# A change to a kernel

A Trainium2 kernel in Tile. Each change is traced through the code before it is run; then its result is given, and at the end why.

## The inputs

From the reference program:

~~~python
D_MODEL = 1024
BATCH = 1
SEQ = 1024
DEPTH = 1
NSA_HEADS = 8
NSA_KV_GROUPS = 2
NSA_HEAD_DIM = 64
CMP_BLOCK = 32
CMP_STRIDE = 16
CMP_HIDDEN = 128
SEL_BLOCK = 64
SEL_TOPK = 8
WINDOW = 512
Q_BLOCK = 128
GLA_HEADS = 4
GLA_DK = 64
GLA_DV = 128
GLA_CHUNK = 64
GLA_LOWRANK = 16
GLA_TAU = 16.0
D_FF = 2816
EPS = 1e-6
NEG_INF = -1e30
FORCE = 1e9
NSA_Q_W = NSA_HEADS * NSA_HEAD_DIM
NSA_KV_W = NSA_KV_GROUPS * NSA_HEAD_DIM
GLA_K_W = GLA_HEADS * GLA_DK
GLA_V_W = GLA_HEADS * GLA_DV
D_MIX = NSA_Q_W + GLA_V_W
IN_SPLITS = (NSA_Q_W, NSA_KV_W, NSA_KV_W, NSA_KV_W, NSA_KV_W, NSA_KV_W, NSA_KV_W, NSA_HEADS * 3, GLA_K_W, GLA_K_W, GLA_V_W, GLA_V_W, GLA_LOWRANK)
D_IN_PROJ = sum(IN_SPLITS)
kernel_name = 'nsa_gla_macaron_hybrid'
_drawn_inputs = setup_inputs
def setup_inputs(seed: int = 0) -> dict:
    key = jax.random.key(seed)
    ks = jax.random.split(key, 24)
    f32 = jnp.float32
    def nrm(k, shape, scale):
        return jax.random.normal(k, shape, f32) * scale
    def gain(k, n):
        return 1.0 + 0.02 * jax.random.normal(k, (DEPTH, n), f32)
    L = DEPTH
    return {
        'x': nrm(ks[0], (BATCH, SEQ, D_MODEL), 1.0),
        'ffn1_norm': gain(ks[1], D_MODEL),
        'ffn1_w_gate': nrm(ks[2], (L, D_MODEL, D_FF), D_MODEL ** -0.5),
        'ffn1_w_up': nrm(ks[3], (L, D_MODEL, D_FF), D_MODEL ** -0.5),
        'ffn1_w_down': nrm(ks[4], (L, D_FF, D_MODEL), D_FF ** -0.5),
        'mix_norm': gain(ks[5], D_MODEL),
        'w_in': nrm(ks[6], (L, D_MODEL, D_IN_PROJ), D_MODEL ** -0.5),
        'nsa_pe_k': nrm(ks[7], (L, CMP_BLOCK, NSA_HEAD_DIM), 0.02),
        'nsa_w1_k': nrm(ks[8], (L, CMP_BLOCK * NSA_HEAD_DIM, CMP_HIDDEN), (CMP_BLOCK * NSA_HEAD_DIM) ** -0.5),
        'nsa_w2_k': nrm(ks[9], (L, CMP_HIDDEN, NSA_HEAD_DIM), CMP_HIDDEN ** -0.5),
        'nsa_pe_v': nrm(ks[10], (L, CMP_BLOCK, NSA_HEAD_DIM), 0.02),
        'nsa_w1_v': nrm(ks[11], (L, CMP_BLOCK * NSA_HEAD_DIM, CMP_HIDDEN), (CMP_BLOCK * NSA_HEAD_DIM) ** -0.5),
        'nsa_w2_v': nrm(ks[12], (L, CMP_HIDDEN, NSA_HEAD_DIM), CMP_HIDDEN ** -0.5),
        'gla_w_a2': nrm(ks[13], (L, GLA_LOWRANK, GLA_K_W), GLA_LOWRANK ** -0.5),
        'gla_b_a': nrm(ks[14], (L, GLA_K_W), 0.1),
        'gla_norm': gain(ks[15], GLA_DV),
        'w_out': nrm(ks[16], (L, D_MIX, D_MODEL), D_MIX ** -0.5),
        'ffn2_norm': gain(ks[17], D_MODEL),
        'ffn2_w_gate': nrm(ks[18], (L, D_MODEL, D_FF), D_MODEL ** -0.5),
        'ffn2_w_up': nrm(ks[19], (L, D_MODEL, D_FF), D_MODEL ** -0.5),
        'ffn2_w_down': nrm(ks[20], (L, D_FF, D_MODEL), D_FF ** -0.5),
        'final_norm': 1.0 + 0.02 * jax.random.normal(ks[21], (D_MODEL,), f32),
    }
def setup_inputs(seed=0):
    import zlib
    import numpy as np
    out = dict(_drawn_inputs(seed))
    spreads = {}
    factors = {'ffn1_norm': 5.148,
     'mix_norm': 3.223,
     'nsa_pe_k': 200.0,
     'nsa_pe_v': 200.0,
     'gla_b_a': 3.404,
     'gla_norm': 21.069,
     'ffn2_norm': 29.276,
     'final_norm': 20.714}
    for name, (base, spread) in spreads.items():
        noise = np.random.default_rng([zlib.crc32(name.encode()), seed]).standard_normal(out[name].shape)
        drawn = base * np.exp(spread * noise) if base else spread * noise
        out[name] = __import__('jax').numpy.asarray(drawn.astype(out[name].dtype))
    for name, factor in factors.items():
        out[name] = (out[name] * factor).astype(out[name].dtype)
    return out
~~~

## The kernel

This version passes the check below. Parts that the changes do not touch are left out, as marked.

~~~python
from contextlib import ExitStack
import concourse.bass as bass
import concourse.tile as tile
from concourse import mybir
F32 = mybir.dt.float32
R32 = mybir.dt.float32r
BF = mybir.dt.bfloat16
I32 = mybir.dt.int32
AF = mybir.ActivationFunctionType
OP = mybir.AluOpType
AX = mybir.AxisListType
PSUM = bass.MemoryType.PSUM
D = 1024
T = 1024
# ... lines 15 to 21 left out
SCR = (3, 0)
# ... lines 23 to 25 left out
PRE, APART, DELAY, QUAD, LA, LB, LC, LD, SD, SE, AHEAD, QM, PA, PB, Y1, Y2, TB, CD, CE, CF, YY, WF, NY = 2, 8, 8, 2, 1, 2, 2, 3, 0, 2, 3, 0, 6, 6, 3, 1, 3, 0, 0, 0, 8, 5, 0
# ... lines 27 to 30 left out
class Layer:
    def __init__(self, ctx, tc, ins, out, dbg):
# ... lines 33 to 42 left out
        self.nt = pool("nt", 2)
# ... lines 44 to 52 left out
    def tick(self, n=1):
        for _ in range(n):
# ... lines 55 to 59 left out
            elif self.side:
                self.turn = True
                try:
                    next(self.side[0])
                except StopIteration:
                    self.side.pop(0)
# ... lines 66 to 70 left out
    def weight(self, i):
# ... lines 72 to 74 left out
        if any(w is self.wtile[i] for w, _ in self.wrest):
# ... lines 76 to 87 left out
    def open_slots(self, n, kind, side="left"):
        stack = ExitStack()
        new = []
        for i in range(n):
            pool = stack.enter_context(self.tc.tile_pool(name=f"{kind}{len(self.stacks)}_{i}", bufs=1, side=side))
# ... lines 93 to 95 left out
    def close_slots(self):
        stack, old = self.stacks.pop()
# ... lines 98 to 102 left out
    def take(self, kinds, name, dt=R32, shape=(128, 2, 512)):
# ... lines 104 to 110 left out
        raise ValueError(f"no slot for {name}")
    def free(self, *tiles):
        for t in tiles:
            self.vacant.append(self.home.pop(id(t))[1])
    def home_of(self, t):
        return self.home.get(id(t))
    def pairs(self, j):
        if self.ring[j] is None:
            self.ring[j] = []
            for _ in range(2):
                s = next(s for s in self.vacant if s[1] == self.ringkind)
# ... lines 122 to 140 left out
    def split(self, hi, lo, src):
        self.nc.scalar.activation(hi, src, AF.Copy)
        self.nc.vector.tensor_tensor(lo, src, hi.bitcast(F32), OP.subtract)
# ... lines 144 to 156 left out
    def fetch(self, n=1):
        for _ in range(n):
# ... lines 159 to 167 left out
            for j in range(2):
                self.nc.scalar.activation(w[j][:, 0], self.wraw[i][:, j * 512:j * 512 + 512], AF.Copy)
# ... lines 170 to 177 left out
    def squares(self, st, x, ts, k, eng, first="acc"):
        nc = self.nc
        n = st["n"] = st.get("n", 0) + 1
        if n == 1 and "acc" in st:
            sq = st["acc"]
        elif n == 1 and first == "acc":
            sq = self.nt.tile([128, 512], F32, name="acc", bufs=1)
        else:
            sq = self.nt.tile([128, 512], F32, name=first if n == 1 else "sq")
        sq = sq[:, :ts.stop - ts.start]
        nc.scalar.activation(sq, x[:, k, ts], AF.Square)
        st.setdefault("sums", []).append(sq)
        if len(st["sums"]) > 2:
            acc, prev, _ = st["sums"]
            eng.tensor_tensor(acc, acc, prev, OP.add)
            del st["sums"][1]
    def total(self, st, eng):
        acc, last = st["sums"]
        eng.tensor_tensor(acc, acc, last, OP.add)
        st["sums"] = [acc]
    def rms(self, st, bank=3):
        nc = self.nc
        sums = st["sums"]
        nt = sums[0].shape[1] // 128
        ss = (self.one_bank(bank) if isinstance(bank, int) else bank[0])[:, :nt]
        for i, sq in enumerate(sums):
            for tt in range(nt):
                nc.tensor.matmul(ss[:, tt:tt + 1], sq[:, tt * 128:tt * 128 + 128], self.ones, start=(i == 0 and tt == 0),
                                 stop=(i == len(sums) - 1 and tt == nt - 1), skip_group_check=True)
        yield
        v = self.small.tile([128, 4], F32, name="v")[:, :nt]
        nc.vector.tensor_scalar(v, ss, 1.0 / D, EPS, op0=OP.mult, op1=OP.add)
        r = self.small.tile([128, 4], F32, name="r")
        nc.gpsimd.tensor_tensor(r[:, :nt], v, self.mhalf[:, :nt], OP.pow)
        yield
        yield
        st["rb"] = (self.one_bank(bank) if isinstance(bank, int) else bank[1])[:, :nt * 128]
        for tt in range(nt):
            nc.tensor.matmul(st["rb"][:, tt * 128:tt * 128 + 128], r[:, tt:tt + 1].to_broadcast([128, 128]),
                             self.ident, start=(tt == 0), stop=(tt == nt - 1), skip_group_check=True)
        yield
    def norm(self, st, x, h, which, half, bank=3, inplace=False, wait=0, pace=1):
# ... lines 220 to 222 left out
        for _ in range(1 + wait):
# ... lines 224 to 226 left out
    def normed(self, rb, x, h, which, half, inplace=False, pace=1):
# ... lines 228 to 230 left out
        for k in range(KT + 2):
            if k > 1:
                lows.pop(0)()
            if k < KT:
                hf = x[:, k, ts] if inplace else self.nt.tile([128, 512], F32, name="hf")
                nc.vector.scalar_tensor_tensor(hf, x[:, k, ts], self.gains[:, which, k:k + 1], rb,
                                               op0=OP.mult, op1=OP.mult)
                lows.append(self.halve(h[half][k], hf))
            for _ in range(int((k + 1) * pace) - int(k * pace)):
                yield
    def halve(self, t, src):
        self.nc.scalar.activation(t[:, 0], src, AF.Copy)
        return lambda: self.nc.vector.tensor_tensor(t[:, 1], src, t[:, 0].bitcast(F32), OP.subtract)
    def lift(self, x, h, which, half, k):
# ... lines 245 to 247 left out
        nc.scalar.activation(hi, xk, AF.Copy, scale=gain)
        nc.vector.scalar_tensor_tensor(h[half][k][:, 1], xk, gain, hi.bitcast(F32), op0=OP.mult, op1=OP.subtract)
    def combine(self, x, B, std, pace=1):
        nc = self.nc
        lo, hi = slice(0, 512), slice(512, T)
# ... lines 253 to 259 left out
        for k in range(4):
            minus(x[:, k, lo], x[:, k, hi], x[:, k, lo])
# ... lines 262 to 264 left out
            minus(x[:, k + 4, hi], x[:, k + 4, hi], x[:, k, lo])
            yield from step()
        lows = []
        for name, k0, ts in (("T2", 4, hi), ("T3", 0, hi), ("T1", 0, lo), ("T4", 4, lo)):
            while self.room("TA") < (5 if self.pos[0] >= 8 * std - 2 else 9):
                self.reserve = 4 * (self.pos[0] >= 8 * std)
                if lows:
                    lows.pop(0)()
                yield
            self.reserve = 0
            t = [self.take("TA", name) for _ in range(4)]
            for k in range(4):
                if name == "T4":
                    minus(x[:, 4 + k, lo], x[:, 4 + k, lo], x[:, 4 + k, hi])
                    yield from step()
                if len(lows) == 2:
                    lows.pop(0)()
# ... lines 282 to 284 left out
        while lows:
            lows.pop(0)()
            yield from step()
    def ffn(self, w, B, rb, std, late, load, raws, hooks):
        nc = self.nc
        S, V, G, W, X, Y, Z, Q, L = [], {}, [], {}, {}, {}, {}, {}, {}
# ... lines 291 to 295 left out
        def stock():
            if not S:
                S.extend(self.take("TA", "S", F32) for _ in range(2))
            return S
        def sums(f, what):
            g, u = raws[f]
            a11, a12, a21, a22 = g[:, :512], g[:, 512:], u[:, :512], u[:, 512:]
            if what:
                V[f] = [self.take("RTA", "v", F32) for _ in range(2)]
            (s1, s2), (s3, s4) = [[t[:, i] for i in range(2)] for t in V[f]]
            for o, p, q, op in ((s1, a21, a22, OP.add), (s2, s1, a11, OP.subtract), (s3, a11, a21, OP.subtract)) \
# ... lines 307 to 313 left out
        def ready(f, q, kinds):
# ... lines 315 to 320 left out
            nc.scalar.activation(t[:, 0], a, AF.Copy)
            def low():
# ... lines 323 to 325 left out
                if q == "A22":
                    self.free(raws.pop(f)[1])
# ... lines 328 to 334 left out
        def product(f, q, b, bank, first, last, post=None, keep=False):
            def mm():
                for _ in range(999):
# ... lines 338 to 346 left out
                if not keep:
                    self.free(W.pop((f, q)))
            seq.append(((f, q), lambda kinds: ready(f, q, kinds), mm, post))
        def extra():
            if not G:
                G.extend(self.take("TA", "g", F32) for _ in range(2))
# ... lines 353 to 357 left out
        def sums2(f, t0, t1):
            if f < HK:
                if f >= std:
                    send(bd[1][f], t0)
                t = self.nt.tile([128, 512], F32, name="sq")
# ... lines 363 to 366 left out
            k, l = f - HK, L.pop(f)
            t = self.nt.tile([128, 512], F32, name="sq")
# ... lines 369 to 378 left out
        def plain(f, half):
            def gate():
                z, u = Q.pop((f, half))
                scale = None if half else rb()
                t0 = L[f][:, 0] if half else extra()[1][:, f % 2]
                t = self.nt.tile([128, 512], F32, name="acc", bufs=1) if half else t0
                if scale is not None:
                    z, u, p = *[self.nt.tile([128, 512], F32, name=n) for n in ("hf", "sq")], (z, u)
# ... lines 387 to 390 left out
                nc.vector.scalar_tensor_tensor(t, t, 1.0, z, op0=OP.add, op1=OP.mult)
                nc.vector.tensor_tensor(t, t, u, OP.mult)
                if half:
                    sums2(f, t0, t)
                    self.free(L.pop(f))
# ... lines 396 to 405 left out
            for m in range(2):
                for i in range(2):
                    product(f, f"A{m + 1}{i + 1}", f"{kind}{i + 1}{half + 1}", lambda m=m: bank(m), i == 0, i == 1,
                            (lambda: todo.append([late if half == 0 else 1, gate])) if m and i else None, half == 0)
        def snap(dst, src):
            nc.scalar.activation(dst, src, AF.Copy)
        def strassen(f):
# ... lines 413 to 421 left out
            def p1():
                st["a"] = self.nt.tile([128, 512], F32, name="hf")
                snap(st["a"], X[f])
            def p2():
                a = st["a"]
                t = st["t"] = extra()[1][:, f % 2]
                nc.vector.tensor_tensor(a, Z.pop(f), a, OP.add)
                nc.scalar.activation(t, a, AF.Tanh, scale=0.5)
                todo.append([0, lambda: nc.vector.scalar_tensor_tensor(t, t, 1.0, a, op0=OP.add, op1=OP.mult)])
            def p6():
                snap(extra()[0][:, 0], X[f])
            def p5():
                snap(G[0][:, 1], X[f])
                todo.append([0, lambda: nc.vector.tensor_tensor(G[0][:, 1], Y[f], G[0][:, 1], OP.add)])
            def p3():
                z = X.pop(f)
                t = st["t1"] = self.nt.tile([128, 512], F32, name="acc", bufs=1)
                nc.scalar.activation(t, z, AF.Tanh, scale=0.5)
                def more():
                    nc.vector.scalar_tensor_tensor(t, t, 1.0, z, op0=OP.add, op1=OP.mult)
                    nc.vector.tensor_tensor(t, t, G[0][:, 1], OP.mult)
                todo.append([0, more])
            def p4():
                t = st["t"]
                nc.vector.tensor_tensor(G[0][:, 0], Y.pop(f), G[0][:, 0], OP.add)
# ... lines 447 to 473 left out
        def stream(room, n=99):
            while loads and n and self.room("TA") > room and (len(have) < AHEAD2 or not room):
                key, srcs = loads.pop(0)
# ... lines 477 to 484 left out
        def used(key):
            uses[key] -= 1
            if not uses[key]:
                self.free(have.pop(key))
        a2, b2, s2 = {}, {}, {}
        def hi_lo(src, kinds, name):
            t = self.take(kinds, name)
            nc.scalar.activation(t[:, 0], src, AF.Copy)
            return t, lambda: minus(t[:, 1], src, t[:, 0].bitcast(F32))
        def ready2(q, k, kinds):
# ... lines 495 to 512 left out
            if q == 5:
                m = need(("M", k))
                nc.vector.tensor_tensor(s, m[:, 0], m[:, 1], OP.add)
# ... lines 516 to 533 left out
        def second(q, k):
# ... lines 535 to 546 left out
            def done(ks):
                for k in ks:
                    self.free(a2.pop((q, k)), b2.pop((q, k)))
            def store(j, cs=slice(0, 512)):
                ot, tc = og * 4 + j, slice(ts.start + cs.start, ts.start + cs.stop)
                nc.vector.scalar_tensor_tensor(x_[0][:, ot, tc], banks[one][j][:, cs], 0.25, x_[0][:, ot, tc],
                                               op0=OP.mult, op1=OP.add)
# ... lines 554 to 609 left out
        def step(i=None):
            n = at_[0]
            key, make = seq[n][:2]
            if make and key not in made:
# ... lines 614 to 620 left out
                made.add(key)
# ... lines 622 to 629 left out
        def go():
            for i, (key, _, mm, post) in enumerate(seq):
# ... lines 632 to 642 left out
                if key[0] == FT - 1 and key[1] in gone:
                    self.free(*B.pop(gone[key[1]]))
# ... lines 645 to 679 left out
    def gates_and_decays(self, gsT, gT, gates, la, wa, w3):
        nc = self.nc
        nc.scalar.activation(w3, wa, AF.Copy)
# ... lines 683 to 687 left out
        nc.vector.tensor_scalar(gates, gates, 0.5, 0.5, op0=OP.mult, op1=OP.add)
# ... lines 689 to 710 left out
    def gla(self, h, qk, la, gv, wr, og_dram, one, work):
# ... lines 712 to 760 left out
        def scores2(i, A, kp):
# ... lines 762 to 764 left out
            nc.scalar.activation(kt, kp, AF.Copy)
# ... lines 766 to 773 left out
        def inter(i, c, o, eb, kv):
# ... lines 775 to 780 left out
            if i < 7 or c == 0:
                for pr in range(2):
                    nc.vector.scalar_tensor_tensor(S[1 - c][:, pr], S[c][:, pr],
                                                   eb[:, pr, c * 64 + 63:c * 64 + 64], kv[:, c, pr],
                                                   op0=OP.mult, op1=OP.add)
        def finish(i, o, sg):
            og = self.nt.tile([128, 512], F32, name="acc", bufs=1).rearrange("p (h t) -> p h t", h=4)
# ... lines 788 to 790 left out
            nc.vector.tensor_reduce(ss, og, AX.X, OP.add)
            nc.vector.tensor_scalar(ss, ss, 4.0 / 128, 4.0 * EPS, op0=OP.mult, op1=OP.add)
            nc.gpsimd.tensor_tensor(ss, ss, self.mhalf, OP.pow)
            og = self.nt.tile([128, 512], F32, name="sq").rearrange("p (h t) -> p h t", h=4)
# ... lines 795 to 825 left out
        for i in range(8):
# ... lines 827 to 853 left out
            nc.vector.scalar_tensor_tensor(sg, sg, 1.0, p4, op0=OP.add, op1=OP.mult)
# ... lines 855 to 864 left out
    def compress(self, X, Kc, Vc, one):
# ... lines 866 to 868 left out
        W = []
# ... lines 870 to 875 left out
        def product(b):
            w1, _, pe = W[b]
# ... lines 878 to 882 left out
        for b, (w1, w2, pe) in enumerate(W):
# ... lines 884 to 886 left out
            nc.vector.tensor_reduce(pb, m.rearrange("p j h -> p h j"), AX.X, OP.add)
# ... lines 888 to 897 left out
            nc.vector.tensor_scalar(z, z, p[:, 128:129], None, op0=OP.add)
            u = one.tile([128, 126], F32, name="u")
            nc.vector.tensor_tensor(u, z, z, OP.mult)
            nc.vector.tensor_scalar(u, u, 0.044715, 1.0, op0=OP.mult, op1=OP.add)
# ... lines 902 to 904 left out
            nc.vector.scalar_tensor_tensor(u, u, 1.0, z, op0=OP.add, op1=OP.mult)
# ... lines 906 to 908 left out
            if b == 0:
                nc.tensor.matmul(p2[:64, :126], w2, u, start=True, stop=True)
                for g in range(2):
                    nc.scalar.activation(Kc[g * 64:g * 64 + 64, g, :63], p2[:64, g * 63:g * 63 + 63], AF.Copy,
                                         scale=0.5)
            else:
# ... lines 915 to 917 left out
                nc.scalar.activation(c[:63], p2[:63, :128], AF.Copy, scale=0.5)
                for g in range(2):
                    cg = c[:63, g * 64:g * 64 + 64]
                    hi = one.tile([64, 64], R32, name="hi")
                    nc.scalar.activation(hi[:63], cg, AF.Copy)
# ... lines 923 to 925 left out
    def queries(self, w, q0, h, Qfd, Q1d, K2, masks, st, early, start):
# ... lines 927 to 934 left out
        for r, half in [(0, 0), (0, 1)] + [(r, half) for half in HF for r in (1, 2, 3)]:
            p = self.fm(w + r, 128, h, half, 2 if half == HF[0] else 1) if r else q0[half]
            q = early() if (r, half ^ HF[0]) in EQ else st.tile([128, 4, 2, 128], R32, name="q")
            qf = self.nt.tile([128, 512], F32, name="hf")
            nc.scalar.activation(qf, p, AF.Copy, scale=0.125)
# ... lines 940 to 944 left out
            nc.sync.dma_start(Q1d[bs, :, :, r].rearrange("b s p t -> p (b s) t"),
                              q.bitcast(F32).rearrange("p b s t -> p (b s) t"))
            if 0 < r < 3 and half == HF[1]:
                self.later(1)
    def keys(self, w, h, K1, K2, V):
        nc = self.nc
        for b in range(2):
            for half in range(2):
                ts = slice(half * 512, half * 512 + 512)
                p = self.fm(w + 4 + b, 128, h, half, 1)
                for g in range(2):
                    pg = p[g * 64:g * 64 + 64]
                    nc.scalar.activation(K1[b, g][:64, ts], pg, AF.Copy)
                    hi = K1[b, g][:64, ts].bitcast(F32)
                    nc.scalar.activation(K1[b, g][64:, ts], hi, AF.Copy)
                    nc.vector.tensor_tensor(K2[b, g][:64, ts], pg, hi, OP.subtract)
            self.later(1)
        def multiply(p, j, i, ks=range(KT)):
            self.tm(p[:, i], w + 6, 256, h, 2 * j + i, ks, first=(i == 0), last=(i == 1))
        def store(p, j):
            for i in range(2):
                nc.scalar.activation(V[:, 2 * j + i, :, :64], p[:, i], AF.Copy)
                nc.vector.tensor_tensor(V[:, 2 * j + i, :, 64:], p[:, i],
                                        V[:, 2 * j + i, :, :64].bitcast(F32), OP.subtract)
        for j in range(4):
            p = self.bank().rearrange("p (i v d) -> p i v d", i=2, v=4)
            multiply(p, j, 0)
            multiply(p, j, 1, range(KT if j < 3 else 4))
            if j < 3:
                store(p, j)
        return lambda: multiply(p, 3, 1, range(4, 8)), lambda: store(p, 3)
    def compressed(self, b, Q, masks, scr, small, bank, out, pcd, seld):
        nc = self.nc
        cm, idb, cs = masks
        many = lambda t: t[:, :, None].to_broadcast([128, 8, 64])
        word = lambda i, n: small[:, i:i + n]
        p = scr[:, :512].rearrange("p (h n) -> p h n", h=8)
        nm, den, gc = word(0, 8), word(8, 8), word(16, 8)
        s = bank().rearrange("p (h n) -> p h n", h=8)
        nc.tensor.matmul(s, self.ident_r, Q[:, 1].bitcast(R32), start=True, stop=False,
                         skip_group_check=True)
        for r in range(4):
            nc.tensor.matmul(s[:, 2 * r:2 * r + 2], Q[:, 0, r * 128:r * 128 + 128], self.Kc, start=False, stop=(r == 3),
                             skip_group_check=True)
            if r % 2:
                yield
        nc.gpsimd.tensor_copy(gc.rearrange("p (r g) -> p r g", g=2),
                              self.gates[:, b, :24].rearrange("p (g r c) -> p r g c", g=2, r=4)[:, :, :, 0])
        yield "read"
        nc.vector.tensor_reduce(nm, s, AX.X, OP.max)
        nc.vector.tensor_tensor(p, s, many(nm), OP.subtract)
        yield
        yield
        nc.scalar.activation(p, p, AF.Exp)
        yield
        yield
        nc.vector.tensor_reduce(den, p, AX.X, OP.add)
        nc.vector.reciprocal(den, den)
        if b == 0:
            nc.vector.tensor_scalar(den, den, cs[:, 128:129], None, op0=OP.mult)
        if b < 4:
            nc.vector.tensor_tensor(den, den, gc, OP.mult)
        yield
        (nc.vector if b < 4 else nc.gpsimd).tensor_tensor(p, p, many(den), OP.mult)
        yield
        yield
        if b >= 4:
            t = scr[:, 512:768].rearrange("p (r g n) -> p r g n", r=2, g=2)
            pr = p.rearrange("p (r g) n -> p r g n", g=2)
            nc.gpsimd.tensor_tensor(t, pr[:, :2], pr[:, 2:], OP.add)
            ip = scr[:, 768:896].rearrange("p (g s f) -> p g s f", g=2, f=4)
            nc.gpsimd.tensor_tensor(ip.rearrange("p g s f -> p g (s f)"), t[:, 0], t[:, 1], OP.add)
            nc.gpsimd.tensor_tensor(p, p, many(gc), OP.mult)
            yield
            yield
            keep = cs[:, 0:64].rearrange("p (b s) -> p b s", b=4)
            add = cs[:, 64:128].rearrange("p (b s) -> p b s", b=4)
            im = word(32, 32).rearrange("p (g s) -> p g s", g=2)
            nc.vector.tensor_reduce(im, ip, AX.X, OP.add)
            nc.vector.tensor_tensor(im[:, :, 1:], im[:, :, 1:], ip[:, :, :15, 3], OP.add)
# ... lines 1025 to 1031 stand in the diff
            nc.tensor.transpose(pT[:, r * 128:r * 128 + 128],
                                p[:, 2 * r:2 * r + 2].rearrange("p g n -> p (g n)"), self.ident)
        if b >= 4:
            tri = cm[:, 256:512].rearrange("p (j i) -> p j i", i=16)[:, None].to_broadcast([128, 2, 16, 16])
            rk = word(64, 32).rearrange("p (g s) -> p g s", g=2)
            c1, c2 = [scr[:, o:o + 256].bitcast(BF).rearrange("p (g j i) -> p g j i", g=2, j=16) for o in (512, 768)]
            vi = im[:, :, None, :].to_broadcast([128, 2, 16, 16])
            vj = im[:, :, :, None].to_broadcast([128, 2, 16, 16])
            nc.vector.tensor_tensor(c1, vi, vj, OP.is_equal)
            nc.vector.tensor_tensor(c2, vi, vj, OP.is_gt)
            yield
            nc.vector.tensor_tensor(c1, c1, tri, OP.mult)
            nc.vector.tensor_tensor(c1, c1, c2, OP.add)
            yield
            nc.vector.tensor_reduce(rk, c1, AX.X, OP.add)
            sel = word(96, 32)
            nc.vector.tensor_scalar(sel.rearrange("p (s g) -> p g s", g=2), rk, 7.5, NEG, op0=OP.is_ge, op1=OP.mult)
        yield
        pt = out()
        f = scr[:, :512]
        nc.scalar.activation(f, pT, AF.Copy)
        yield
        nc.scalar.activation(pt[:, 0], f, AF.Copy)
        yield
        nc.gpsimd.tensor_tensor(pt[:, 1], f, pt[:, 0].bitcast(F32), OP.subtract)
        if b >= 4:
            for _ in range(Y1):
                yield
            sT = bank()[:32, :128]
            nc.tensor.transpose(sT, sel, self.ident)
            yield
            sv = scr[:32, 512:640]
            nc.scalar.activation(sv.bitcast(R32), sT, AF.Copy)
            nc.scalar.dma_start(seld[b - 4].rearrange("s g t -> (s g) t"), sv)
        yield
        yield
        nc.gpsimd.dma_start(pcd[b], pt.bitcast(F32))
    def braid(self, chains, apart, delay):
        chains, live, wait = list(chains), {}, 0
        for _ in range(delay):
            yield
        while chains or live:
            wait -= 1
            if chains and wait <= 0 and chains[0][0] not in live:
                slot, c = chains.pop(0)
                live[slot] = c
                wait = apart
            for slot in list(live):
                try:
                    next(live[slot])
                except StopIteration:
                    del live[slot]
            yield
    def products(self, b, br, rs, g, Q, K1, K2, masks):
        nc = self.nc
        idb, md, mw = masks[1], masks[0][:, :128], masks[0][:, 128:256]
        lo = max(0, b - 4) if br else 0
        n = (b + 1 - lo) * 128
        nr = len(rs)
        nch = 2 if n > 512 else 1
        w = n // nch
        s = self.pair()
        if nr == 4:
            s = s.rearrange("p c (i w) -> p (c i) w", i=2)
        per = 2 if nr == 4 else 1
        for i, r in enumerate(rs):
            for c in range(nch):
                k0 = lo * 128 + c * w
                for j, kk in enumerate((K1, K2)):
                    nc.tensor.matmul(s[:, i + c, :w], Q[:, j, r], kk[br, g][:, k0:k0 + w],
                                     start=(j == 0 and i % per == 0), stop=False, skip_group_check=True)
            spots = [(n - 128, md)]
            if br and b >= 4:
                spots.append((0, mw))
            for m0, m in spots:
                c = i + m0 // w
                o0 = m0 % w
                nc.tensor.matmul(s[:, c, o0:o0 + 128], idb, m, start=False, stop=(i % per == per - 1),
                                 skip_group_check=True)
        return lo, n, nch, s[:, :nr * nch, :w]
    def attention(self, queries, Q, pcd, K1, K2, V, og_dram, h0, masks, first, store):
        nc, tc, ins, gates, Vc = self.nc, self.tc, self.ins, self.gates, self.Vc
        with ExitStack() as ctx:
            pp = ctx.enter_context(tc.tile_pool(name="pp", bufs=PB))
            tp = ctx.enter_context(tc.tile_pool(name="tp", bufs=5))
            one = ctx.enter_context(tc.tile_pool(name="one", bufs=1))
            sp = ctx.enter_context(tc.tile_pool(name="sp", bufs=2))
            cnt = [0, 0]
            pp.tile([128, 640], F32, name="p", tag="p1")
            def soft(b, br, rs, g, Q):
                lo, n, nch, sv = first.pop(0) if first else self.products(b, br, rs, g, Q, K1, K2, masks)
                nr = len(rs)
                if nr * n > 640 or not br or b == 0:
                    p = pp.tile([128, 1024], F32, name="p", tag="p0", bufs=PA)
                else:
                    p = pp.tile([128, 640], F32, name="p", tag="p1")
                p = p[:, :nr * n].rearrange("p (r n) -> p r n", r=nr)
                den = sp.tile([128, 4], F32, name="den1", bufs=4)
                nm = sp.tile([128, 4], F32, name="nm1", bufs=4)
                def top():
                    if nr == 1:
                        nc.vector.tensor_reduce(nm[:, :1], sv, AX.XY, OP.max, negate=True)
                    else:
                        nc.vector.tensor_reduce(nm[:, :nr], sv, AX.X, OP.max, negate=True)
                def exp():
                    for i in range(nr):
                        nc.scalar.activation(p[:, i].rearrange("p (c w) -> p c w", c=nch), sv[:, i * nch:i * nch + nch],
                                             AF.Exp, bias=nm[:, i:i + 1], accum_out=den[:, i:i + 1])
                def scale():
                    rd = sp.tile([128, 4], F32, name="rd", bufs=4)
                    nc.vector.reciprocal(rd[:, :nr], den[:, :nr])
                    for i, r in enumerate(rs):
                        hd = g * 4 + r
                        gt = gates[:, b, hd * 3 + 1 + br:hd * 3 + 2 + br]
                        eng = nc.vector if b < SD or b < SE and i == 0 else nc.gpsimd
# ... lines 1147 to 1153 stand in the diff
                        return
                    late.pop(0)[1]()
            def tiles(b, br, g, P, st):
                lo, nk = P[0]["lo"], P[0]["nk"]
                heads = [p for u in P for p in u["p"]]
                def step(k):
                    cnt[0] += 1
                    t = self.one_bank((0, 1, 3)[cnt[0] % TB])
                    for r in range(4):
                        nc.tensor.transpose(t[:, r * 128:r * 128 + 128], heads[r][:, k * 128:k * 128 + 128],
                                            self.ident)
                    yield
                    pt = tp.tile([128, 2, 512], R32, name="pt", tag="pt")
                    if b < CF and k == 0:
                        nc.vector.tensor_copy(pt[:, 0], t)
                    else:
                        nc.scalar.activation(pt[:, 0], t, AF.Copy)
                    yield
                    nc.vector.tensor_tensor(pt[:, 1], t, pt[:, 0].bitcast(F32), OP.subtract)
                    def product():
                        if br and k == 0:
                            st["o", g] = self.one_bank(2)
                            mm(st["o", g], Vc[:, g], st["pc"][:, g], start=True, stop=False, skip_group_check=True)
                        o, v = st["o", g], V[:, lo + k, 2 * br + g]
                        last = not br and k == nk - 1
                        mm(o, v, pt[:, 0], start=False, stop=False, skip_group_check=True)
                        mm(o, v, pt[:, 1], start=False, stop=last, skip_group_check=True)
# ... lines 1181 to 1200 stand in the diff
                    nc.vector.tensor_copy(hi.bitcast(R32), lo)
                else:
                    nc.scalar.activation(hi.bitcast(R32), lo, AF.Copy)
                yield
                nc.gpsimd.tensor_tensor(lo.bitcast(R32), lo, hi, OP.subtract)
                half, ts = b // 4, slice(b % 4 * 128, b % 4 * 128 + 128)
                eng = nc.gpsimd if (b, g) == ORDER[-1] else nc.sync
                for s, t in enumerate((hi, lo)):
                    eng.dma_start(og_dram[half][g * 64:g * 64 + 64, s, 0:4, ts],
                                  t.rearrange("p (r t) -> p r t", r=4))
                stored[0] += half == 0
            ends, res = [], {}
# ... lines 1213 to 1219 stand in the diff
                if stored[0] == 8:
                    stored[0] = 0
                    for k in range(KT):
                        nc.sync.dma_start(h0[k].bitcast(F32), og_dram[0][:, :, k])
            def scores(n):
                if n >= len(units):
                    return None
                b, g, br, rs = units[n]
                if rs[0] == 0 and br:
                    i = ORDER.index((b, g)) + AHEAD
                    if i < 16:
                        Q[ORDER[i]] = queries(*ORDER[i])
                if rs[0] == 0 and br and b not in res:
                    pc = tp.tile([128, 2, 512], R32, name="pct", tag="pct", bufs=3)
                    for i in range(4):
                        nc.sync.dma_start(pc[i % 2 * 64:i % 2 * 64 + 64, i // 2].bitcast(F32),
                                          pcd[b, i // 2 * 64:i // 2 * 64 + 64, i % 2])
                    res[b] = {"pc": pc}
                return soft(b, br, rs, g, Q[b, g])
            work, done, prev, P = [], [], None, {}
            nxt = scores(0)
            for n, (b, g, br, rs) in enumerate(units):
                cur, slot[0] = nxt, n
                for d in done:
                    d[0] += 1
                if done and done[0][0] > (LA if b < QUAD else LB if b < 4 else LC if b == 4 else LD):
                    work += done.pop(0)[1]
                    quota, owed = max(len(work) * len(rs) / 4, QM), 0.5
                take = []
                if work:
                    owed += quota
                    take = [work.pop(0) for _ in range(min(int(owed), len(work)))]
                    owed -= len(take)
                cur["top"]()
                if prev:
                    prev["scale"]()
                for t in 2 * take[:2]:
                    next(t)
                cur["exp"]()
                if n == 1:
                    store()
                for t in take[:2]:
                    next(t)
                nxt = scores(n + 1)
                flush(2)
                for t in take[2:]:
                    for _ in range(3):
                        next(t)
                flush(2)
                prev = cur
                step_ends()
                P.setdefault((b, g, br), []).append(cur)
                if rs[-1] == 3:
                    done.append([0, tiles(b, br, g, P[b, g, br], res[b])])
                if (b, g, br, rs[0]) == (*ORDER[-2], 1, 0):
                    self.weights(self.wproj)
                    self.owed = 0
                    self.raws(0)
                if n == len(units) - WF:
                    self.fetch()
                elif n > len(units) - WF:
                    self.settle()
                first_half()
            prev["scale"]()
            for _, d in done:
# ... lines 1285 to 1290 stand in the diff
                if len(work) - i < 5:
                    step_ends()
                first_half()
            flush()
        return step_ends, ends
    def mixer(self, x, h, w, free_x, new_x):
        nc, tc, ins = self.nc, self.tc, self.ins
        xs = self.xs
        Qfd = self.dram.tile([8, 128, 4, 128], F32, name="Qfd")
        Q1d = self.dram.tile([8, 2, 128, 4, 128], F32, name="Q1d")
        og = [self.dram.tile([128, 2, KT, 512], F32, name=f"og{i}") for i in range(2)]
        c0 = ExitStack()
        with ExitStack() as c2:
            gp = c2.enter_context(tc.tile_pool(name="gp", bufs=1))
            la = gp.tile([128, 8, 256], F32, name="la")
            qk = gp.tile([128, 4, T], F32, name="qk")
            with ExitStack() as c1:
                one = c1.enter_context(tc.tile_pool(name="one", bufs=1))
                gsT = one.tile([96, T], R32, name="gsT")
                gT = one.tile([32, T], F32, name="gT")
                unit = one.tile([64, 1], F32, name="unit")
                nc.gpsimd.dma_start(unit, ins["c_unit"])
                X = [one.tile([128, 2, 8, 64], F32, name=f"X{b}") for b in range(2)]
                def ev(i, half, p):
                    ts = slice(half * 512, half * 512 + 512)
                    if i == 0:
                        for o in (0, 64):
                            nc.scalar.activation(gsT[o:o + 32, ts], p[:32], AF.Identity, bias=unit[:32])
                        nc.scalar.activation(gT[:, ts], p[32:64], AF.Copy)
                        nc.vector.scalar_tensor_tensor(gsT[32:64, ts], p[:32], unit[:32], gsT[:32, ts].bitcast(F32),
                                                       op0=OP.add, op1=OP.subtract)
                    elif i > 2:
                        nc.scalar.activation(qk[:, i - 3, ts], p, AF.Copy, scale=0.125 if i < 5 else 1.0)
                    else:
                        p2 = p.rearrange("p (n j e) -> p n j e", j=8, e=2)
                        for g in range(2):
                            for e in range(2):
                                f = nc.vector.tensor_copy if e else nc.scalar.copy
                                f(X[i - 1][e * 64:e * 64 + 64, g, :, half * 32:half * 32 + 32]
                                  .rearrange("p j n -> p n j"), p2[g * 64:g * 64 + 64, :, :, e])
                for half in range(2):
                    if half:
                        self.drain()
                    for i in range(3 if half else 6):
                        ev(i, half, self.fm(w + i, 64 if i == 0 else 128, h, half))
                        if half:
                            self.later(1)
                free_x()
                mc = c0.enter_context(tc.tile_pool(name="mc", bufs=1, side="right"))
                gates = self.gates = mc.tile([128, 8, 32], F32, name="gates")
                Kc = self.Kc = mc.tile([128, 2, 64], F32, name="Kc")
                Vc = self.Vc = mc.tile([128, 2, 128], R32, name="Vc")
                cp = c1.enter_context(tc.tile_pool(name="cp", bufs=2))
                wa = cp.tile([96, 256], F32, name="wa", bufs=1)
                for o in (0, 32, 64):
                    nc.gpsimd.dma_start(wa[o:o + 32], ins["w_a2"])
                w3 = cp.tile([96, 256], R32, name="w3", bufs=1)
                comp = self.compress(X, Kc, Vc, cp)
                next(comp)
                next(comp)
                self.side.append(self.braid([(0, self.gates_and_decays(gsT, gT, gates, la, wa, w3)), (1, comp)], 4, 0))
                for i, half in ((3, 1), (4, 1), (5, 1), (6, 0), (6, 1)):
                    ev(i, half, self.fm(w + i, 128, h, half))
                    if half:
                        self.later(1)
                self.drain()
            gq = c2.enter_context(tc.tile_pool(name="gq", bufs=1))
            work = c2.enter_context(tc.tile_pool(name="work", bufs=2))
            gv = gq.tile([128, 8, 512], F32, name="gv")
            gla = self.gla(h, qk, la, gv, w + 11, og, gq, work)
            next(gla)
            for i in range(8):
                p = self.one_bank(i % 2)
                self.tm(p, w + 7, 512, h, i)
                nc.scalar.activation(gv[:, i], p, AF.Copy)
            self.later(4)
            self.drain()
            next(gla)
            q0 = []
            self.nbank = 2
            for half in range(2):
                q0.append(self.fm(w + 15, 128, h, half))
            for _ in gla:
                pass
        with ExitStack() as c3:
# ... lines 1376 to 1379 left out
            V = vp.tile([128, 8, 4, 128], R32, name="V")
# ... lines 1381 to 1414 left out
            def start(half):
# ... lines 1416 to 1420 left out
                else:
                    while due:
                        load(due.pop(0))
            def chain(n, slot):
                b = EARLY[n]
                while n not in Qf or slot > 1 and HF[1] not in there:
                    yield
                if not room:
                    words = self.nt.tile([128, 512], F32, name="acc", bufs=1)
                    pairs = [self.pair() for _ in range(2)]
                    room.extend([words, [pairs[0][:, 0], pairs[1][:, 0], self.one_bank(3), pairs[0][:, 1]], {}])
                if slot not in room[2]:
                    room[2][slot] = self.ring[SCR[slot // 2]][slot % 2][0].tile([128, 1024], F32, name="scr", tag="s")
                words, banks, scr = room
                c = self.compressed(
                    b, Qf[n], masks, scr[slot], words[:, slot * 128:slot * 128 + 128], lambda: banks[slot],
# ... lines 1437 to 1446 left out
            with tc.tile_pool(name="st", bufs=1, side="right") as st:
# ... lines 1448 to 1464 left out
            h = [[self.take("T", "h") for _ in range(KT)]]
            step_ends, ends = self.attention(queries, Q, pcd, K1, K2, V, og, h[0], masks, first, store)
# ... lines 1467 to 1469 left out
        h.append([self.take("A", "h") for _ in range(KT)])
# ... lines 1471 to 1476 left out
        while ends:
# ... lines 1478 to 1487 left out
    def run(self, ffn=True):
# ... lines 1489 to 1501 left out
        h = [[self.take("AT", "h") for _ in range(KT)] for _ in range(2)]
# ... lines 1503 to 1544 left out
        def first(std):
# ... lines 1546 to 1552 left out
            for half, t0 in enumerate((0, 24)):
                yield from until(t0)
                if half:
                    for _ in range(2):
                        next(rms[0])
                for k in range(KT):
                    if half and t0 + k == 28:
                        for _ in range(2):
                            next(rms[0])
                    self.squares(ns[half], x, slice(half * 512, half * 512 + 512), k, nc.vector, "hf" if half else "acc")
                    yield from until(t0 + k + 1)
                    if half and t0 + k == 30:
                        nc.scalar.activation(rb[:, 0], ns[0]["rb"], AF.Copy)
                self.total(ns[half], nc.vector)
            yield from until(36)
            for _ in range(2):
                next(rms[1])
            yield from until(40)
            for _ in range(2):
                next(rms[1])
# ... lines 1573 to 1582 left out
            for k in range(KT + 2):
                if k > 1:
                    lows.pop(0)()
# ... lines 1586 to 1597 left out
        def post(ts, ot):
# ... lines 1599 to 1601 left out
            if "acc" not in ns2[half]:
                ns2[half]["acc"] = self.nt.tile([128, 512], F32, name="acc", bufs=1) if half else acc[0][:, 0]
# ... lines 1604 to 1611 left out
        def mixed(half):
            hm[half] = [self.take("A", "h") for _ in range(KT)]
# ... lines 1614 to 1627 left out
        step, settle, go = self.ffn(w1, B, lambda: rms_of[0][:, 0], std, 5, loader(w1), raws,
                                    {"post": post, "x": again(ins["xT"]), (10, "A22"): self.round_consts,
                                     ("2", 3, 2): lambda: self.raws(0), ("3", 0): lambda: self.later(2),
                                     (std, "A11"): lambda: self.free(*B.pop("12"), rms_of[0])})
# ... lines 1632 to 1655 left out
        def finish(st, ts, bank, wait):
            x = xb[0]
            for _ in range(wait):
# ... lines 1659 to 1681 left out
        step, settle, go = self.ffn(w2, B, lambda: None, std, 1, loader(w2), raws,
                            {"post": post2, "x": again(xs), "parts": (slice(0, 256), slice(256, 512)), (std, "A11"): lambda: self.free(*B.pop("12"))})
        for half in range(2):
            ts = slice(half * 512, half * 512 + 512)
            for i in range(2 * half, KT + 2 * half):
                ot = i % KT
                p = self.fm(i, 128, h, half)
                nc.vector.tensor_tensor(x[:, ot, ts], x[:, ot, ts], p, OP.add)
# ... lines 1690 to 1701 left out
            hg[half] = [self.take("AT" if half else "TA", "h") for _ in range(KT)]
# ... lines 1703 to 1729 left out
    at = dict(q=0, kc=512, vc=640, ks=768, vs=896, kw=1024, vw=1152, gn=1280, gq=1304, gk=1560, gv=1816,
              gr=2328, ga=2840)
# ... lines 1732 to 1736 left out
    tiles = [feat(np.concatenate([col("ga", 0, 16), zero(16), col("gn", 0, 24), zero(72)], 1))]
# ... lines 1738 to 1755 left out
def constants():
# ... lines 1757 to 1764 left out
    same = (i[:, None] <= i[None]) & (i[:, None] // 64 == i[None] // 64)
# ... lines 1766 to 1792 left out
    add = np.where(ok, np.where(forced, f(1e9), f(0)), f(-1e9)).reshape(128, 64)
    valid = (i >= 31).astype(f)[:, None]
    c["c_sel"] = np.concatenate([keep, add, valid], 1)
# ... lines 1796 to 1812 left out
~~~

## The check

Each version is built for the chip and then run in the instruction-level simulator with its race detector on. The run must end, and the outputs must be finite and agree with the reference within bounds. A version can fail by a data race, a semaphore race, a deadlock, NaN or inf, wrong values, a read of memory that it has not written, or a refusal by the build. The simulator fills memory that was never written with NaN and refuses most reads of bytes that still belong to an earlier tile. Tile gives a tile its slot at its first write; tiles of one tag take their slots in the order in which the code first writes them, while other ready work may be reordered; a deadlock over slots is found when the kernel is built. The race detector takes semaphore waits and drains, with what follows from them, as order. Queue order serves between TensorE's matmuls and transposes, except in the row-tile case below; on another engine it does not order a compute instruction's write after an earlier compute instruction's read, whatever the distance. It also counts as data races, when nothing orders them, two engines on one PSUM bank and 32-partition quadrant, reads included; two matmuls from different row tiles of one tiling mode into one bank and quadrant; and two Pool instructions in which different Q7 cores both read or both write the same 16 partitions, the cores being counted from each operand's start partition. A wait on an engine's compute instruction covers its earlier compute instructions. Most reads of SBUF or PSUM bytes last written under another tensor's name are refused, padding included.

## Change 1, to the kernel above

~~~diff
--- before.py
+++ after.py
@@ -1025,7 +1025,7 @@
             nc.vector.tensor_tensor(im, im, keep[:, b - 4, None, :].to_broadcast([128, 2, 16]), OP.mult)
             nc.vector.tensor_tensor(im, im, add[:, b - 4, None, :].to_broadcast([128, 2, 16]), OP.add)
             yield
-        for _ in range(Y2 + (b >= 4)):
+        for _ in range(Y2 + (b >= 4 or b == 0)):
             yield
         pT = bank()
         for r in range(4):
@@ -1147,7 +1147,7 @@
                         eng.tensor_scalar(p[:, i], p[:, i], rd[:, i:i + 1], gt, op0=OP.mult, op1=OP.mult)
                 return dict(p=[p[:, i] for i in range(nr)], lo=lo, nk=n // 128, top=top, exp=exp, scale=scale)
             mm = nc.tensor.matmul
-            late, slot, stored = [], [0], [0]
+            late, slot, stored, fresh = [], [0], [0], []
             def flush(keep=0):
                 while len(late) > keep:
                     if keep and late[0][0] and ends and ends[-1][1] == slot[0]:
@@ -1181,20 +1181,15 @@
                         if last:
                             ends.append((collect(b, g, o), slot[0]))
                             next(ends[-1][0])
+                            fresh[:] = [ends[-1][0]]
                     late.append((br and k == 0, product))
                     yield
                 return [step(k) for k in range(nk)]
             def collect(b, g, o):
-                f = self.nt.tile([128, 512], F32, name="sq")
-                if b < CD:
-                    nc.vector.tensor_copy(f, o)
-                else:
-                    nc.scalar.activation(f, o, AF.Copy)
+                lo = self.nt.tile([128, 512], F32, name="hf")[:64]
+                nc.scalar.activation(lo, o[64:], AF.Copy)
                 yield
-                lo = self.nt.tile([128, 512], F32, name="hf")[:64]
-                nc.scalar.activation(lo, f[64:], AF.Copy)
-                yield
-                nc.gpsimd.tensor_tensor(lo, f[:64], lo, OP.add)
+                nc.vector.tensor_tensor(lo, o[:64], lo, OP.add)
                 yield
                 hi = self.nt.tile([128, 512], F32, name="hf")[:64]
                 if b < CE:
@@ -1213,7 +1208,11 @@
             units = [(b, g, br, rs) for b, g in ORDER for br in (1, 0)
                      for rs in (((0, 1, 2, 3),) if b < QUAD else ((0, 1), (2, 3)) if b < 4 else ((0,), (1,), (2,), (3,)))]
             def step_ends():
-                for _ in range(2 * len(ends) - 1):
+                n = 2 * len(ends) - 1
+                if fresh:
+                    next(fresh.pop())
+                    n -= 1
+                for _ in range(n):
                     if ends and next(ends[0][0], ends) is ends:
                         ends.pop(0)
             def first_half():
@@ -1285,6 +1284,8 @@
                 work += d
             for i, t in enumerate(work):
                 slot[0] += 1
+                if fresh:
+                    next(fresh.pop())
                 for _ in t:
                     pass
                 flush(2)
~~~

### Trace

1. The hunks, in the diff's order.
- `compressed`: the wait before `pT = bank()` gains one yield for `b == 0`, so Y2 = 1 becomes 2.
- `attention`: adds `fresh`, a Python list holding at most one generator.
- `product`: after `last`, stores the new collector in `fresh`.
- `collect`: drops tile `f` (tag "sq"). `lo` (tag "hf") is written in the first step, straight from PSUM bank 2. The add moves from Pool to VectorE and reads `o[:64]`. There is one step fewer.
- `step_ends`: advances the collector in `fresh` first and takes one from the count.
- Tail loop: advances the collector in `fresh` at the top of each trip.

2. Extra yield for `b == 0`. It moves only the transposes and what follows them, all inside one generator. `pT` comes from `lambda: banks[slot]`, fixed per slot, and `braid` starts no second chain on a live slot. `p` stays in `scr`, which belongs to that chain. The drain of this chain before `pcd[0]` is read lies in left-out lines, so nothing is concluded there. No printed line makes the delay harmful.

3. Operands of the new collector. `nc.scalar.activation(lo, o[64:], AF.Copy)` reads PSUM partitions 64 to 127 and writes SBUF partitions 0 to 63. ScalarE may read PSUM. `nc.vector.tensor_tensor(lo, o[:64], lo, OP.add)` has one PSUM and one SBUF input. The Trainium skill's PSUM page allows VectorE one PSUM tensor input, so this is within the rule. All 64 partitions of `lo` are written before they are read. The hang with two SBUF inputs in different quadrants does not apply, since only one input is in SBUF. Legal.

4. Bank 2: is `o` read a second time after the next group has been traced into that bank? The second read comes with `next(fresh.pop())`. In the main loop, `flush` returns when `late[0][0]` is set and `ends[-1][1] == slot[0]`, so the next group's first product is not traced in the slot where a collector began. `step_ends()` runs at the end of that slot and emits the add. The next slot may then trace the new group.
In the tail, `slot[0] += 1` is followed at once by the `fresh` pop, before `flush(2)`. The final `flush()` follows a trip with `len(work) - i < 5`, whose `step_ends()` has emptied `fresh`. The bank is read in time in the traced order, and the two reads are on different engines but ordered through `lo`. This suspicion closes.

5. `next(fresh.pop())` without a default: can it raise StopIteration? The generator in `fresh` has made one step. Any `step_ends` takes it from `fresh` before touching `ends[0]`. It therefore makes its second step and reaches a yield.

6. Tag "hf" in `self.nt`, made by `pool("nt", 2)`. Uses that want one buffer give `bufs=1`, so the 2 reads as two slots for "hf". A collector takes two "hf" tiles, `lo` and `hi`. `hi` is copied from `lo`, then `lo - hi` goes back into `lo`, then both are sent out. So `lo` cannot be released before `hi` has been written.
Previously `lo` was first written in the second step, and only `step_ends` made second steps, on `ends[0]` alone. Collector B could not take `lo` before collector A had finished. Now `lo` is taken in the first step, inside `product`, whatever state A is in. Can `lo_B` come between `lo_A` and `hi_A`?

7. When does `hi_A` come? If A begins in slot n, `step_ends` in slot n has len(ends) = 1 and count 1; `fresh` uses it, leaving 0. `hi_A` comes in `step_ends` of slot n+1, after that slot's flushes. The question is whether B may begin in slot n+1.

8. First trips by hand. The definition of `ORDER` is left out. `first_half` waits for eight stores with `half == 0`, and `res[b]` is shared by both groups, which fits ascending b with both g side by side; this is taken as the order (0,0), (0,1), (1,0), and so on. QUAD = 2, so b = 0 and 1 have one unit of four heads per branch. Call a group's first product F and its last L.
- Unit 0 enters `done` at the end of slot 0. LA = 1, so its one tile enters `work` in slot 2; quota is 1*4/4 = 1 and owed 0.5, so one is taken. It gets two nexts, then the third, which appends to `late`. `late` = [F00].
- Slot 3: `late` = [F00, L00].
- Slot 4: F01 is added, length 3; `flush(2)` runs F00.
- Slot 5: L01 is added, `late` = [L00, F01, L01]; `flush(2)` runs L00. A begins and `lo_A` takes one "hf" slot. `step_ends` emits only A's add.
- Slot 6: unit 4, (1,0,1), has n = 256 and two tiles; quota is 2 and both are taken. `late` = [F01, L01, F10, next]. `flush(2)` finds `ends[-1][1]` = 5 and slot 6, so the guard is open. It runs F01, then, length still 3, L01. B begins and `lo_B` is written.
- At the end of slot 6, `ends` = [A, B] and n = 3. `fresh` gives B's add, n = 2, and only then does `next(ends[0][0])` reach `hi_A`.

9. Consequence. The first writes of "hf" run `lo_A`, `lo_B`, `hi_A` in code order. Both slots are held at `hi_A`. `lo_A` is released after the subtract and its DMA, which need `hi_A`. `lo_B` is released after its own subtract, which needs `hi_B`, later still under the same tag. Neither slot can be freed first. Reordering cannot help, because first writes under one tag keep code order. If a `qf` of `queries` falls between, it frees itself and does not change the cycle.

10. Other spacings. With one collector every two slots, as among b = 1 groups, `hi_A` comes in n+1 and `lo_B` in n+2. `lo_B` then waits for A's release, which does not depend on B, so that case ends. Longer groups are further apart. The harmful case is the jump from one tile per unit to two.

11. Weighing. Bank 2's late second read closes on `flush`'s guard together with the pop in `step_ends`, and the operands are legal. The "hf" cycle is met when the kernel is built, before any value is computed. It depends on two slots and on b = 0's two groups standing before b = 1, both supported by printed lines but not wholly printed. The forecast is a deadlock over slots found by the build.

Verdict before the run: it deadlocks (chance of passing: 24 in 100).

### Result

The version deadlocked.

~~~text
DeadlockException: Deadlock detected!
Tile hf_8496 (needed by I-8497, InstActivation from kernel.py::1198) is waiting for a slot of tag 'hf' (without tag= or offset=, a tile's tag is its name) of pool 'nt' (bufs=2); all of that tag's slots are held by hf_8441, hf_8493.
Tile pair_8565 (needed by I-8566, InstMatmult from kernel.py::1101) is waiting for a slot of tag 's' of pool 'pp2' (bufs=2); all of that tag's slots are held by pair_8471, pair_8538.
If the tiles on a line above must be live at the same time, raise bufs= for their tag or give some of them another tag.
  line 1809, in kernel: with tile.TileContext(nc) as tc:
~~~

## Trying a fix

Steps 8 and 9 found this. hf_8496, needed at line 1198, is the older collector's hi; holders hf_8441 and hf_8493 fit its lo and the next lo. The repair can keep the waiting lo tiles off hi's tag. Tag "sq", which dropped f used, serves; pair_8565 likely only follows.

~~~diff
--- before.py
+++ after.py
@@ -1187,5 +1187,5 @@
                 return [step(k) for k in range(nk)]
             def collect(b, g, o):
-                lo = self.nt.tile([128, 512], F32, name="hf")[:64]
+                lo = self.nt.tile([128, 512], F32, name="sq")[:64]
                 nc.scalar.activation(lo, o[64:], AF.Copy)
                 yield
~~~

With lo under "sq", hi of the oldest collector waits only for "hf" tiles that end without a later lo. A third lo may wait for the first, whose hi is free to come. Both tags exist at this size, so space should hold. The risk is lo living longer than f did beside left-out users of "sq", or a fault elsewhere that the deadlock hid. Both seem smaller than the cycle removed. Chance of passing: 85 in 100.

The patched version passed the check.

The pass confirms that the build no longer deadlocks and that values and races hold; the patched version was not run on a chip. The patch cures the fault and keeps the two-read collector. `lo` holds its "sq" slot until the stores, longer than `f` did. That this left room for other users of "sq" rested on left-out lines, and only the pass shows that it did. A further "hf" slot might serve instead, untried.

## Why change 1 failed

The rule is that a tile takes its slot at its first write, in code order within a tag; it comes from the check's description. In the kernel before the change the first step took "sq" for `f`, and `lo` came in a second step, made by `step_ends` on `ends[0]` alone. In code order a collector therefore took both its "hf" tiles before the next collector took one.

On a chip. The build stops while the instructions are being ordered, so no program exists and nothing reaches a chip.

The trace in hindsight. The forecast of a deadlock was right, and steps 8 and 9 decided it. Recounted with LA = 1 and QUAD = 2, A begins in slot 5 and B in slot 6, and `step_ends` then has n = 3, of which B's add takes one.

Step 8 rested on `ORDER`, which is left out, and the message names no group. Step 6's reading of `pool("nt", 2)` is confirmed by the message and, with step 7, holds. Steps 3 to 5, on the operands, bank 2 and `fresh`, are borne out by the patched version, which keeps all of those lines and passed. Step 9's remark on `qf` and step 10's "Longer groups are further apart" were not tested alone.

To carry over. When an edit moves a tile's first write to an earlier step of generators that overlap, list the first writes of that tag in code order across all generators live at once, and check against the tag's slots that an older one can still get each tile it needs before it can release one.
